# A change to a kernel

A Trainium2 kernel in raw Bass. Each change is traced through the code before it is run; then its result is given, and at the end why.

## The inputs

From the reference program:

~~~python
D_MODEL = 1024
BATCH = 1
SEQ = 128
DEPTH = 4
DEC_BATCH = 1
DEC_SEQ = 512
PAST_LEN = 128
GRID_W = 64
N_MIXERS = 3
N_FNET_LAYERS = (DEPTH + 2) // N_MIXERS
N_POOL_LAYERS = (DEPTH + 1) // N_MIXERS
N_MLA_LAYERS = DEPTH // N_MIXERS
N_FOURIER_GROUPS = 4
FOURIER_GROUP = D_MODEL // N_FOURIER_GROUPS
POOL_WINDOWS = (2, 4, 8, 16)
N_POOL_GROUPS = len(POOL_WINDOWS)
POOL_GROUP = D_MODEL // N_POOL_GROUPS
N_HEADS = 8
QK_NOPE = 128
QK_ROPE = 64
V_HEAD = 128
Q_RANK = 768
KV_RANK = 512
ROPE_AXIS = QK_ROPE // 2
ROPE_BASE = 10000.0
Q_BLOCK = 128
SM_SCALE = (QK_NOPE + QK_ROPE) ** -0.5
D_FF = 2816
CONV_W = 3
N_MOD = 6
EPS = 1e-6
kernel_name = 'hybrid_fnet_pool_mla_diffusion_step'
_drawn_inputs = setup_inputs
def setup_inputs(seed: int = 0) -> dict:
    key = jax.random.key(seed)
    ks = jax.random.split(key, 24)
    def nrm(k, shape, scale):
        return jax.random.normal(k, shape, jnp.float32) * scale
    D = D_MODEL
    return {
        'x_prompt': nrm(ks[0], (BATCH, SEQ, D), 1.0),
        'x_sample': nrm(ks[1], (DEC_BATCH, DEC_SEQ, D), 1.0),
        'cache_ckv': nrm(ks[2], (DEC_BATCH, N_MLA_LAYERS, PAST_LEN, KV_RANK), 1.0),
        'cache_kpe': nrm(ks[3], (DEC_BATCH, N_MLA_LAYERS, PAST_LEN, QK_ROPE), 1.0),
        'c': nrm(ks[4], (DEC_BATCH, D), 1.0),
        'c_ctx': nrm(ks[5], (D,), 1.0),
        'w_ada': nrm(ks[6], (DEPTH, D, N_MOD * D), D ** -0.5),
        'b_ada': nrm(ks[7], (DEPTH, N_MOD * D), 0.02),
        'w_fnet': nrm(ks[8], (N_FNET_LAYERS, D, D), D ** -0.5),
        'w_pool': nrm(ks[9], (N_POOL_LAYERS, N_POOL_GROUPS, POOL_GROUP, POOL_GROUP), POOL_GROUP ** -0.5),
        'pool_scale': 1.0 + nrm(ks[10], (N_POOL_LAYERS, D), 0.1),
        'w_dq': nrm(ks[11], (N_MLA_LAYERS, D, Q_RANK), D ** -0.5),
        'g_q': 1.0 + nrm(ks[12], (N_MLA_LAYERS, Q_RANK), 0.1),
        'w_uq': nrm(ks[13], (N_MLA_LAYERS, Q_RANK, N_HEADS * (QK_NOPE + QK_ROPE)), Q_RANK ** -0.5),
        'w_dkv': nrm(ks[14], (N_MLA_LAYERS, D, KV_RANK + QK_ROPE), D ** -0.5),
        'g_kv': 1.0 + nrm(ks[15], (N_MLA_LAYERS, KV_RANK), 0.1),
        'w_ukv': nrm(ks[16], (N_MLA_LAYERS, KV_RANK, N_HEADS * (QK_NOPE + V_HEAD)), KV_RANK ** -0.5),
        'w_o': nrm(ks[17], (N_MLA_LAYERS, N_HEADS * V_HEAD, D), (N_HEADS * V_HEAD) ** -0.5),
        'w_ffn_in': nrm(ks[18], (DEPTH, D, 2 * D_FF), D ** -0.5),
        'w_ffn_conv': nrm(ks[19], (DEPTH, CONV_W, 2 * D_FF), CONV_W ** -0.5),
        'b_ffn_conv': nrm(ks[20], (DEPTH, 2 * D_FF), 0.02),
        'w_ffn_out': nrm(ks[21], (DEPTH, D_FF, D), D_FF ** -0.5),
        'g_final': 1.0 + nrm(ks[22], (D,), 0.1),
    }
def setup_inputs(seed=0):
    import zlib
    import numpy as np
    out = dict(_drawn_inputs(seed))
    spreads = {}
    factors = {'cache_ckv': 4.129, 'cache_kpe': 7.408, 'g_q': 8.0, 'b_ffn_conv': 2.903}
    for name, (base, spread) in spreads.items():
        noise = np.random.default_rng([zlib.crc32(name.encode()), seed]).standard_normal(out[name].shape)
        drawn = base * np.exp(spread * noise) if base else spread * noise
        out[name] = __import__('jax').numpy.asarray(drawn.astype(out[name].dtype))
    for name, factor in factors.items():
        out[name] = (out[name] * factor).astype(out[name].dtype)
    return out
~~~

## The kernel

This version passes the check below. Parts that the changes do not touch are left out, as marked.

~~~python
from contextlib import ExitStack
import concourse.bass as bass
import numpy as np
from concourse import mybir
P = 128
D = 1024
KC = D // P
CTX, LAT, PAST = 128, 512, 128
GAP = 2
LAT0 = CTX + GAP
LAT1 = LAT0 + LAT
W = LAT1 + GAP
HALF = W // 2
DEPTH = 4
N_MOD = 6
MODS = N_MOD * KC
# ... lines 17 to 19 left out
GROUPS, GROUP = 4, 256
POOL_WINDOWS = (2, 4, 8, 16)
HEADS, NOPE, ROPE, VH = 8, 128, 64, 128
Q_RANK, KV_RANK = 768, 512
QC, RC = Q_RANK // P, KV_RANK // P
SM_SCALE = (NOPE + ROPE) ** -0.5
EPS = 1e-6
UNIT = 1024
SLOTS = 4
KEYS = LAT1 + PAST
KW = KEYS + GAP
KHALF = KW // 2
NK = LAT + PAST
SHALF = NK // 2
KTILES = NK // P
PADW = 8 + CTX + 8 + LAT + 8
# ... lines 36 to 38 left out
CHAN_AT, CTX_AT, SEQ_AT = 0, 2 * GROUP, 2 * GROUP + 130
CTX_COS, CTX_SIN = CTX // 2 + 2, CTX // 2
SEQ_COS, SEQ_SIN = LAT // 2 + 2, LAT // 2
TABLE_COLS = SEQ_AT + 4 * (SEQ_COS + SEQ_SIN)
EVEN_COLS, ODD_COLS = SEQ_COS + CTX_COS, SEQ_SIN + CTX_SIN
FOLDED = 2 * GROUPS + 1
# ... lines 45 to 54 stand in the diff
TABLES_MLA, TABLES_ROPE = 16, 32
EDGE = 8
SPANS = [slice(0, HALF), slice(HALF, W)]
PIECES = [[(0, slice(0, CTX)), (1, slice(LAT0, HALF))], [(1, slice(HALF, LAT1))]]
# ... lines 59 to 74 left out
C_ORDER = (5, 6, 7, 8, 0, 1, 2, 3, 4)
# ... lines 76 to 82 stand in the diff
    units = [("token", 1), ("table", 0), ("table", 1), ("token", 2), ("token", 3), ("table", 2), ("token", 4),
# ... lines 84 to 108 left out
        self.unit = 0
        self.result = 0
# ... lines 111 to 113 left out
        self.rounded = 0
# ... lines 115 to 118 left out
        self.score = 0
# ... lines 120 to 124 left out
def build_backbone(nc, a):
# ... lines 126 to 129 left out
    ds = bass.ds
    n_units = a["stream"].shape[0]
    with ExitStack() as ctx:
        sem = lambda name: ctx.enter_context(nc.semaphore(name))
        pb = lambda name, shape: ctx.enter_context(nc.psum_tensor(name, shape, f32))
        at = [(nc.sbuf_base + 31) // 32 * 32]
        def place(name, shape, dt=f32, offset=None):
            size = 4 * int(np.prod(shape[1:]))
            where = at[0] if offset is None else offset
            if offset is None:
                at[0] += size
            assert where + size <= nc.sbuf_usable_end, name
            return nc.alloc_sbuf_tensor_at(name, shape, dt, offset=where, align_bytes=4)
        x = place("x", [P, KC, W])
        h_at = at[0]
        h_hi, h_lo = place("h_hi", [P, KC, W], f32r), place("h_lo", [P, KC, W], f32r)
        folded = [place(f"folded{p}", [P, FOLDED, EVEN_COLS], f32r, h_at + 4 * KC * W * p) for p in range(2)]
        token_hi, token_lo = (place(f"token_{n}", [P, 5, D], f32r, h_at + 4 * KC * W * p) for p, n in enumerate(("hi", "lo")))
        raw = [place(f"raw{s}", [P, UNIT]) for s in range(SLOTS)]
        w_hi = [place(f"w_hi{s}", [P, UNIT], f32r) for s in range(2)]
        w_lo = [place(f"w_lo{s}", [P, UNIT], f32r) for s in range(2)]
        rows_at = at[0]
        rows = place("rows", [P, 7, W])
        nyquist_raw = place("nyquist_raw", [P, UNIT], f32, rows_at)
        first_products = [place(f"first_products{z}", [P, UNIT], f32, rows_at + 12 * W + 4 * UNIT * z) for z in range(2)]
# ... lines 155 to 157 left out
        ident, ones, perm = place("ident", [P, P]), place("ones", [P, P], f32r), place("perm", [P, P])
# ... lines 159 to 173 left out
        cq_hi = place("cq_hi", [P, QC, W], f32r, g_at)
        cq_lo = place("cq_lo", [P, QC, W], f32r, g_at + 4 * QC * W)
        cache = place("cache", [P, RC + 1, PAST], f32, g_at)
# ... lines 177 to 184 stand in the diff
        tables_at = e_at + 8 * (W + 2) + 4 * W
# ... lines 186 to 191 left out
        ckv_hi, ckv_lo = place("ckv_hi", [P, RC, KW], f32r), place("ckv_lo", [P, RC, KW], f32r)
        kpe_hi, kpe_lo = place("kpe_hi", [P, KW], f32r), place("kpe_lo", [P, KW], f32r)
        v_at = at[0]
        v_hi, v_lo = place("v_hi", [P, 6, 2 * VH], f32r), place("v_lo", [P, 6, 2 * VH], f32r)
        k_hi, k_lo = place("k_hi", [P, KW], f32r), place("k_lo", [P, KW], f32r)
        qpe_hi, qpe_lo = place("qpe_hi", [P, W], f32r), place("qpe_lo", [P, W], f32r)
# ... lines 198 to 221 left out
        tab_cos, tab_sin = row(5), row(6)
        sum_q, rstd_q = row(3), row(4)
        probs = [row(3), row(4)]
        q_raw, q_rot = row(0), row(1)
        acc = [pb("acc0", [P, 2, 512]), pb("acc1", [P, 2, 512])]
        sacc = [pb("sacc0", [P, 2, 512]), pb("sacc1", [P, 2, 512])]
        halves = lambda t: t[:, :, 0:HALF]
        two = lambda ap: ap.rearrange("p (a b) -> p a b", a=2)
# ... lines 230 to 234 left out
        unit_done = [sem(f"unit_done{s}") for s in range(SLOTS)]
        weights_hi = sem("weights_hi")
        result_ready = sem("result_ready")
        result_taken = sem("result_taken")
        result_rounded = sem("result_rounded")
# ... lines 240 to 273 left out
        rope_step = sem("rope_step")
        score_ready = sem("score_ready")
        score_taken = sem("score_taken")
        top_done = sem("top_done")
        bias_done = sem("bias_done")
# ... lines 279 to 283 left out
        latent_ready = sem("latent_ready")
        sum_cleared = sem("sum_cleared")
        conv_padded = sem("conv_padded")
        cached = sem("cached")
# ... lines 288 to 296 left out
        CXS, LTS = slice(0, CTX), slice(LAT0, LAT1)
# ... lines 298 to 303 left out
        def strip(i, size=512):
# ... lines 305 to 311 left out
        def spectrum_pieces(c):
            bank = token_bank(c)
            return [(slice(first, last), bank[:, part, first - EVEN_COLS * part:last - EVEN_COLS * part], z)
                    for part, first, last, z in ((0, 0, SEQ_COS, 1), (0, SEQ_COS, EVEN_COLS, 0),
                                                 (1, EVEN_COLS, EVEN_COLS + SEQ_SIN, 1), (1, EVEN_COLS + SEQ_SIN, W, 0))]
        def seq_table(p, t, odd):
            at_ = SEQ_AT + t * (SEQ_COS + SEQ_SIN)
            return tables[p][:, at_ + SEQ_COS:at_ + SEQ_COS + SEQ_SIN] if odd else tables[p][:, at_:at_ + SEQ_COS]
        def ctx_table(p, odd):
# ... lines 321 to 333 stand in the diff
            n.result += 2 * count
# ... lines 335 to 357 left out
        def _(sp):
            for s in range(SLOTS):
                sp.dma_start(raw[s][:], a["stream"][s]).then_inc(raw_ready[s], 16)
            with sp.Fori(1, n_units // SLOTS) as i:
                for s in range(SLOTS):
                    sp.wait_ge(unit_done[s], i)
# ... lines 364 to 366 left out
        def _(pool):
# ... lines 368 to 375 left out
            def ring(slot, split, size=UNIT, pieces=1):
                cut(slot, split, w_hi[slot % 2][:, 0:size], w_lo[slot % 2][:, 0:size], size, pieces)
# ... lines 378 to 484 left out
        def _(pe):
            n = Counts()
            def product(outs, lhs, rhs, first=True, last=True):
                for half, o in enumerate(outs):
                    for z, (lp, rp) in enumerate(((0, 0), (0, 1), (1, 0))):
                        done = nc.tensor.matmul(o, lhs[lp], rhs[rp][half], start=first and z == 0,
                                                stop=last and z == 2)
                return done
            def token_halves(hi, lo):
                return [[t[:, 0:HALF], t[:, HALF:W]] for t in (hi, lo)]
            def acc_halves(p, size=HALF):
                return [acc[p][:, b, 0:size] for b in range(2)]
            def weights(slot, k, width=P):
                return [w[slot % 2][:, k * width:(k + 1) * width] for w in (w_hi, w_lo)]
            def uses(*units):
                return [(u % SLOTS, u // SLOTS + 1) for u in units]
            def keep_busy(bank, count):
                for _ in range(count):
                    nc.tensor.matmul(bank[:, 0:2 * P], ones[:], ones[:].rearrange("p (a b) -> p a b", a=1).broadcast_to([P, 2, P]),
                                     start=True, stop=True)
# ... lines 505 to 666 left out
            def wait_unit(u):
                pe.wait_ge(unit_done[u % SLOTS], u // SLOTS + 1)
# ... lines 669 to 811 left out
            def rotate(source, out):
                for b in range(2):
                    done = nc.tensor.matmul(out[:, b, 0:HALF], perm[:], source[:, b * HALF:(b + 1) * HALF],
                                            start=True, stop=True)
                done.then_inc(result_ready, 1)
            def unit_product(out, unit, size, rhs, first=True, last=True, k0=0):
                pe.wait_ge(unit_done[unit % SLOTS], unit // SLOTS + 1)
# ... lines 819 to 821 left out
            def latents():
# ... lines 823 to 833 left out
                unit_product(bank_halves(r - n.result), u + 1, 4, h_of, first=False, k0=4).then_inc(result_ready, 1)
# ... lines 835 to 847 left out
                keep_busy(sacc[0][:, 0, :], IDLE_IN_LATENTS)
                pe.wait_ge(result_taken, r)
# ... lines 850 to 952 stand in the diff
                if layer == 0:
# ... lines 954 to 956 left out
                elif kind == "fnet":
# ... lines 958 to 969 left out
        def _(act):
            n = Counts()
            def round_unit(slot, use, hi, size, free=None):
                act.wait_ge(raw_ready[slot], 16 * use)
                if free is not None:
                    act.wait_ge(result_ready, free)
                nc.scalar.activation(hi, raw[slot][:, 0:size], ACT.Copy).then_inc(weights_hi, 1)
            def round_ring(slot, use, free=None, size=UNIT):
                round_unit(slot, use, w_hi[slot % 2][:, 0:size], size, free)
            def take(r, pieces):
                act.wait_ge(result_ready, r + 1)
                for dst, src in pieces:
                    done = nc.scalar.activation(dst, src, ACT.Copy)
                done.then_inc(result_rounded, 1)
# ... lines 984 to 1306 left out
            def mla(layer):
# ... lines 1308 to 1315 left out
                ring = lambda j, free: round_ring((u0 + j) % SLOTS, (u0 + j) // SLOTS + 1, free,
                                                  (LATENT_SIZES + HEAD_SIZES)[j])
                def latent(r, raw_, previous):
# ... lines 1319 to 1322 left out
                    nc.scalar.activation(two(row(SQ)), halves(latent_bank(r - r0)), ACT.Square).then_inc(latent_squared, 1)
# ... lines 1324 to 1330 left out
                act.wait_ge(rope_step, 3)
# ... lines 1332 to 1340 left out
                act.dma_start(a["state_ckv"], ckv_raw[:, :, CXS]).then_inc(stored, 16)
                act.dma_start(a["state_kpe"], kpe_raw[0:ROPE, CXS]).then_inc(stored, 16)
# ... lines 1343 to 1346 left out
                act.wait_ge(cached, 2)
                for m in range(QC):
                    act.wait_ge(latent_normed, RC + m + 1)
                    nc.scalar.activation(cq_hi[:, m, :], cq_raw[:, m, :], ACT.Copy).then_inc(latent_rounded, 1)
                act.wait_ge(stored, 32)
                act.wait_ge(latent_ready, 1 + RC + QC)
# ... lines 1353 to 1362 stand in the diff
                act.wait_ge(result_taken, n.result)
# ... lines 1364 to 1427 stand in the diff
            def load_layer(layer):
# ... lines 1429 to 1462 left out
        def _(dve):
# ... lines 1464 to 1514 left out
            def take(r, rounded, pieces):
                dve.wait_ge(result_rounded, rounded)
                for lo, hi, src in pieces:
                    done = nc.vector.tensor_tensor(lo, src, hi.bitcast(f32), ALU.subtract)
                done.then_inc(result_taken, 1)
# ... lines 1520 to 1935 left out
            def mla(layer):
# ... lines 1937 to 1956 left out
                nc.vector.memset(sum_q, 0.0).then_inc(rope_step, 1)
                dve.wait_ge(rope_step, 2)
# ... lines 1959 to 1963 left out
                nc.vector.tensor_tensor(kpe_sin[:], kpe_sin[:], kpe_cos[:], ALU.add).then_inc(rope_step, 1)
                dve.wait_ge(rope_step, 3)
# ... lines 1966 to 1983 left out
                dve.wait_ge(latent_normed, RC + QC)
                for m in range(QC):
                    lo_part(RC + 2 + m, cq_hi[:, m, :], cq_lo[:, m, :], cq_raw[:, m, :], latent_ready, latent_rounded)
                n.result += 12
# ... lines 1988 to 2085 stand in the diff
                    {"fnet": fnet, "pool": pool_mix, "mla": mla}[kind](layer)
# ... lines 2087 to 2100 left out
def _fourier_units():
# ... lines 2102 to 2104 left out
    def halves(size, cos_cols):
        a = angle(size)
        cos = np.zeros((size, cos_cols))
        cos[:, :size // 2 + 1] = np.cos(a[:, :size // 2 + 1])
        return cos / np.sqrt(size), np.sin(a[:, :size // 2]) / np.sqrt(size)
# ... lines 2110 to 2113 left out
    flat = np.concatenate([*chan.reshape(2, P, GROUP), *halves(CTX, CTX_COS), *seq], 1).astype(np.float32)
# ... lines 2115 to 2162 left out
        for part, (first, count) in enumerate(PARTS):
# ... lines 2164 to 2204 left out
        lo, hi = np.clip(t - w // 2, 0, 2 * EDGE), np.clip(t - w // 2 + w, 0, 2 * EDGE)
# ... lines 2206 to 2242 left out
    ckv = r["out_state_ckv"].transpose(1, 0, 2).reshape(KV_RANK, CTX)
    return (np.ascontiguousarray(y[:, :CTX].T)[None], np.ascontiguousarray(y[:, LAT0:LAT1].T)[None],
            np.ascontiguousarray(ckv.T)[None, None], np.ascontiguousarray(r["out_state_kpe"].T)[None, None])
~~~

## The check

Each version is built for the chip and then run in the instruction-level simulator with its race detector on. The run must end, and the outputs must be finite and agree with the reference within bounds. A version can fail by a data race, a semaphore race, a deadlock, NaN or inf, wrong values, a read of memory that it has not written, or a refusal by the build. The simulator fills memory that was never written with NaN and refuses most reads of bytes that still belong to an earlier tile.

## Change 1, to the kernel above

~~~diff
--- before.py
+++ after.py
@@ -45,10 +45,25 @@
 STAGE1, STAGE2 = 10, FOLDED
 LATENT_SIZES = [UNIT] * RC + [UNIT // 2] * 2 + [UNIT] * QC
 HEAD_SIZES = [RC * P, QC * P, QC * P, RC * 2 * VH, RC * P, QC * P]
-T_RESULTS = [[10, 12, 14, 18, 20], [22, 24, 26, 28, 30]]
-O_RESULTS = [[11, 13, 15, 19, 21], [23, 25, 27, 29, 31]]
-K_RESULTS, QPE_RESULT, Q_RESULTS, ROTATION = [0, 16], 1, [2, 17], 3
-V_RESULT = 4
+def head_results():
+    first = lambda q: [(q, "keys", 0), (q, "turned", 0), (q, "queries", 0)]
+    order = first(0)
+    for q in range(HEADS // 2):
+        order += [(q, "rotated", 0)] + [(q, "values", t) for t in range(6)]
+        for hh in range(2):
+            between = [(q, "keys", 1), (q, "queries", 1)] if hh == 0 else first(q + 1) if q + 1 < HEADS // 2 else []
+            order += [(q, "probs", (hh, 0)), (q, "probs", (hh, 1)), (q, "out", (hh, 0)), (q, "probs", (hh, 2))]
+            order += between[0:1] + [(q, "probs", (hh, 3))]
+            order += between[1:2] + [(q, "out", (hh, 2)), (q, "probs", (hh, 4))]
+            order += between[2:3] + [(q, "out", (hh, 4))]
+    return order
+HEAD_RESULTS = head_results()
+HEAD_ROUNDED = [(q, "turned", 0) if name == "rotated" else (q, name, which)
+                for q, name, which in HEAD_RESULTS if name != "turned"]
+def head_place(q, name, which=0):
+    return HEAD_RESULTS.index((q, name, which))
+def head_rounded(q, name, which=0):
+    return HEAD_ROUNDED.index((q, name, which)) + 1
 Q_TILES = [(LAT0 + P * t, LAT0, SHALF, 2) for t in range(4)] + [(0, 0, CTX, 1)]
 FIRST_LOADS = 16 * 2
 SMALL_LOADS = 16 * 4
@@ -76,7 +91,7 @@
 TABLE_UNITS = 3
 WIDE = 32
 IDLE_BEFORE_STATISTICS, IDLE_BEFORE_FFN = 34, {0: 48, 1: 56, 3: 36}
-IDLE_IN_LATENTS, IDLE_IN_HEAD = 22, (0, 0, 7, 12, 7)
+IDLE_IN_LATENTS, IDLE_IN_HEAD = 22, 7
 def first_units():
     pe = lambda *units: [("pe", u) for u in units]
     dve = lambda *units: [("dve", u) for u in units]
@@ -177,8 +192,8 @@
         tail = g_at + 8 * QC * W
         ckv_raw = place("ckv_raw", [P, RC, W], f32, tail)
         q_hi, q_lo = place("q_hi", [P, W], f32r, tail), place("q_lo", [P, W], f32r, tail + 4 * W)
-        pt_hi = place("pt_hi", [P, KTILES, P], f32r, tail + 8 * W)
-        pt_lo = place("pt_lo", [P, KTILES, P], f32r, tail + 8 * W + 4 * NK)
+        pt_hi = place("pt_hi", [P, 2, NK], f32r, tail + 8 * W)
+        h_both = place("h_both", [P, 2 * KC, W], f32r, h_at)
         e_at = at[0]
         conv = [place(f"conv{j}", [P, W + 2], f32, e_at + 4 * (W + 2) * j) for j in range(2)]
         gated = place("gated", [P, W], f32, e_at + 8 * (W + 2))
@@ -321,13 +336,16 @@
             return tables[p][:, CTX_AT + odd * CTX_COS:CTX_AT + CTX_COS + odd * CTX_SIN]
         def stage2_size(j):
             return EVEN_COLS if j <= GROUPS else ODD_COLS
+        def pt_lo(q, hh):
+            last = q == HEADS // 2 - 1 and hh == 1
+            return cq_lo[:, 0:2, 0:NK] if last else h_both[:, KC - 1:2 * KC:KC, 0:NK]
         def transposed_pieces(dst, src, tiles):
-            flat = lambda z0, z1: dst[:, z0:z1, :].rearrange("p a b -> p (a b)")
             if tiles == 1:
-                return [(flat(0, 1), src[:, 0, 0:P])]
-            return [(flat(0, 4), src[:, 0, :]), (flat(4, 5), src[:, 1, 0:P])]
-        def head_out(dst, i, h2, hh, q0):
-            return dst[:, ds(4 * i + 2 * h2 + hh, 1), q0:q0 + P].rearrange("p o t -> p (o t)")
+                return [(dst[:, 0:P], src[:, 0, 0:P])]
+            return [(dst[:, 0:4 * P], src[:, 0, :]), (dst[:, 4 * P:5 * P], src[:, 1, 0:P])]
+        def head_out(dst, q, hh, t):
+            q0 = Q_TILES[t][0]
+            return dst[:, 2 * q + hh, q0:q0 + (2 * P if t < 4 else P)]
         def after_ffn_in(n, layer, count):
             n.unit += 4 * count if ada_in_ffn(layer) else 2 * count
             n.split += 2 * count
@@ -850,103 +868,124 @@
                 statistics(sum_q)
                 n.result, n.unit = r, u
             def attention():
-                with pe.Fori(0, 2) as i:
-                    for h2 in range(2):
-                        r = n.result + 64 * i + 32 * h2
-                        s = n.score + 20 * i + 10 * h2
-                        use = lambda j: n.unit // SLOTS + 3 * i + (6 * h2 + j) // SLOTS + 1
-                        slot = lambda j: (6 * h2 + j) % SLOTS
-                        def accumulator(index):
-                            pe.wait_ge(result_taken, r + index - 1)
-                            return index % 2
-                        def project_unit(index, j, size, half, source, ready=None, ready_from=0):
-                            pe.wait_ge(unit_done[slot(j)], use(j))
-                            p = accumulator(index)
-                            for k in range(size):
-                                if ready is not None:
-                                    pe.wait_ge(ready, ready_from + k + 1)
-                                done = product(acc_halves(p, half), weights(slot(j), k),
-                                               [[c[:, k, 0:half], c[:, k, half:2 * half]] for c in source],
-                                               k == 0, k == size - 1)
-                            done.then_inc(result_ready, 1)
-                        def values(t):
-                            p = accumulator(V_RESULT + t)
-                            first = [0, LAT0, LAT0 + P, LAT0 + 2 * P, LAT0 + 3 * P, LAT1][t]
-                            for k in range(RC):
-                                done = product([acc[p][:, 0, 0:2 * VH]],
-                                               [c[:, k, first:first + P] for c in (ckv_hi, ckv_lo)],
-                                               [[w] for w in weights(slot(3), k, 2 * VH)], k == 0, k == RC - 1)
-                            done.then_inc(result_ready, 1)
-                        def scores(hh, t):
-                            q0, k0, width, banks = Q_TILES[t]
-                            b = (5 * hh + t) % 2
-                            head_rows = slice(ROPE * hh, ROPE * hh + ROPE)
-                            if t == 0:
-                                pe.wait_ge(result_taken, r + Q_RESULTS[hh] + 1)
-                                pe.wait_ge(rope_step, 3 + (2 * i + h2 + 1) * 3)
-                            pe.wait_ge(score_taken, s + 5 * hh + t + 1)
-                            keys = lambda src, rows_: [[src_[rows_, k0 + width * z:k0 + width * (z + 1)]
-                                                        for z in range(banks)] for src_ in src]
-                            out = [sacc[b][:, z, 0:width] for z in range(banks)]
-                            product(out, [q[:, q0:q0 + P] for q in (q_hi, q_lo)],
-                                    keys((k_hi, k_lo), slice(0, P)), True, False)
-                            product(out, [q[head_rows, q0:q0 + P] for q in (qpe_hi, qpe_lo)],
-                                    keys((kpe_hi, kpe_lo), head_rows), False, True
-                                    ).then_inc(score_ready, 1)
-                        def transpose(hh, t):
-                            q0, k0, width, banks = Q_TILES[t]
-                            pe.wait_ge(score_taken, s + 5 * hh + t + 3)
-                            p = accumulator(T_RESULTS[hh][t])
-                            for z in range(width * banks // P):
-                                done = nc.tensor.transpose(acc[p][:, z // 4, (z % 4) * P:(z % 4 + 1) * P],
-                                                           probs[(5 * hh + t) % 2][:, z * P:(z + 1) * P], ident[:])
-                            done.then_inc(result_ready, 1)
-                        def weigh(hh, t):
-                            q0, k0, width, banks = Q_TILES[t]
-                            tiles = width * banks // P
-                            pe.wait_ge(result_taken, r + T_RESULTS[hh][t] + 1)
-                            p = accumulator(O_RESULTS[hh][t])
-                            for z in range(tiles):
-                                v = z + 1 if t < 4 else 0
-                                done = product([acc[p][:, 0, 0:P]],
-                                               [vv[:, v, hh * VH:(hh + 1) * VH] for vv in (v_hi, v_lo)],
-                                               [[pt[:, z, :]] for pt in (pt_hi, pt_lo)],
-                                               z == 0, z == tiles - 1)
-                            done.then_inc(result_ready, 1)
-                        cq, ckv = (cq_hi, cq_lo), (ckv_hi, ckv_lo)
-                        if h2 == 0:
-                            pe.wait_ge(cached, 2)
-                            pe.wait_ge(latent_ready, 1 + RC)
-                        project_unit(K_RESULTS[0], 0, RC, KHALF, ckv)
-                        project_unit(QPE_RESULT, 1, QC, HALF, cq, latent_ready, 1 + RC)
-                        project_unit(Q_RESULTS[0], 2, QC, HALF, cq)
-                        p = accumulator(ROTATION)
-                        pe.wait_ge(result_taken, r + QPE_RESULT + 1)
-                        rotate(q_raw, acc[p])
-                        pe.wait_ge(unit_done[slot(3)], use(3))
-                        for t in range(6):
-                            values(t)
-                            if t in (1, 3):
-                                scores(0, t // 2)
-                        for t in range(3):
-                            transpose(0, t)
-                            scores(0, t + 2)
-                            weigh(0, t)
-                        project_unit(K_RESULTS[1], 4, RC, KHALF, ckv)
-                        project_unit(Q_RESULTS[1], 5, QC, HALF, cq)
-                        transpose(0, 3)
-                        scores(1, 0)
-                        weigh(0, 3)
-                        transpose(0, 4)
-                        scores(1, 1)
-                        weigh(0, 4)
-                        for t in range(5):
-                            transpose(1, t)
-                            if t < 3:
-                                scores(1, t + 2)
-                            keep_busy(acc[1][:, 1, :], IDLE_IN_HEAD[t])
-                            weigh(1, t)
-                n.result += 128
+                r = n.result
+                cq, ckv = (cq_hi, cq_lo), (ckv_hi, ckv_lo)
+                def accumulator(index):
+                    pe.wait_ge(result_taken, r + index - 1)
+                    return index % 2
+                def project_unit(q, name, which, j, size, half, source, ready=None, ready_from=0):
+                    u = n.unit + len(HEAD_SIZES) * q + j
+                    wait_unit(u)
+                    p = accumulator(head_place(q, name, which))
+                    for k in range(size):
+                        if ready is not None:
+                            pe.wait_ge(ready, ready_from + k + 1)
+                        done = product(acc_halves(p, half), weights(u % SLOTS, k),
+                                       [[c[:, k, 0:half], c[:, k, half:2 * half]] for c in source],
+                                       k == 0, k == size - 1)
+                    done.then_inc(result_ready, 1)
+                def keys(q, hh):
+                    project_unit(q, "keys", hh, 4 * hh, RC, KHALF, ckv)
+                def turned(q):
+                    project_unit(q, "turned", 0, 1, QC, HALF, cq, *((latent_ready, 1 + RC) if q == 0 else ()))
+                def queries(q, hh):
+                    project_unit(q, "queries", hh, 2 + 3 * hh, QC, HALF, cq)
+                def values(q, t):
+                    u = n.unit + len(HEAD_SIZES) * q + 3
+                    if t == 0:
+                        wait_unit(u)
+                    p = accumulator(head_place(q, "values", t))
+                    first = [0, LAT0, LAT0 + P, LAT0 + 2 * P, LAT0 + 3 * P, LAT1][t]
+                    for k in range(RC):
+                        done = product([acc[p][:, 0, 0:2 * VH]],
+                                       [c[:, k, first:first + P] for c in (ckv_hi, ckv_lo)],
+                                       [[w] for w in weights(u % SLOTS, k, 2 * VH)], k == 0, k == RC - 1)
+                    done.then_inc(result_ready, 1)
+                def scores(q, hh, t):
+                    q0, k0, width, banks = Q_TILES[t]
+                    b = (5 * hh + t) % 2
+                    head_rows = slice(ROPE * hh, ROPE * hh + ROPE)
+                    if t == 0:
+                        pe.wait_ge(result_taken, r + head_place(q, "queries", hh) + 1)
+                        pe.wait_ge(rope_step, 3 + (q + 1) * 3)
+                    pe.wait_ge(score_taken, n.score + 10 * q + 5 * hh + t + 1)
+                    of_keys = lambda src, rows_: [[src_[rows_, k0 + width * z:k0 + width * (z + 1)]
+                                                   for z in range(banks)] for src_ in src]
+                    out = [sacc[b][:, z, 0:width] for z in range(banks)]
+                    product(out, [q_[:, q0:q0 + P] for q_ in (q_hi, q_lo)],
+                            of_keys((k_hi, k_lo), slice(0, P)), True, False)
+                    product(out, [q_[head_rows, q0:q0 + P] for q_ in (qpe_hi, qpe_lo)],
+                            of_keys((kpe_hi, kpe_lo), head_rows), False, True
+                            ).then_inc(score_ready, 1)
+                def transpose(q, hh, t):
+                    q0, k0, width, banks = Q_TILES[t]
+                    pe.wait_ge(score_taken, n.score + 10 * q + 5 * hh + t + 3)
+                    p = accumulator(head_place(q, "probs", (hh, t)))
+                    for z in range(width * banks // P):
+                        done = nc.tensor.transpose(acc[p][:, z // 4, (z % 4) * P:(z % 4 + 1) * P],
+                                                   probs[(5 * hh + t) % 2][:, z * P:(z + 1) * P], ident[:])
+                    done.then_inc(result_ready, 1)
+                def weigh(q, hh, t):
+                    size = 2 if t < 4 else 1
+                    tiles = KTILES if t < 4 else 1
+                    pe.wait_ge(result_taken, r + head_place(q, "probs", (hh, t + size - 1)) + 1)
+                    p = accumulator(head_place(q, "out", (hh, t)))
+                    for z in range(tiles):
+                        v = z + 1 if t < 4 else 0
+                        done = product([acc[p][:, 0, 0:size * P]],
+                                       [vv[:, v, hh * VH:(hh + 1) * VH] for vv in (v_hi, v_lo)],
+                                       [[pt[:, 0:size, z * P:(z + 1) * P]] for pt in (pt_hi, pt_lo(q, hh))],
+                                       z == 0, z == tiles - 1)
+                    done.then_inc(result_ready, 1)
+                def idle_before(q, hh, t):
+                    index = head_place(q, "out", (hh, t))
+                    pe.wait_ge(result_taken, r + index - 1)
+                    keep_busy(acc[index % 2][:, 1, :], IDLE_IN_HEAD)
+                pe.wait_ge(cached, 2)
+                pe.wait_ge(latent_ready, 1 + RC)
+                keys(0, 0)
+                turned(0)
+                queries(0, 0)
+                for q in range(HEADS // 2):
+                    last = q == HEADS // 2 - 1
+                    p = accumulator(head_place(q, "rotated"))
+                    pe.wait_ge(result_taken, r + head_place(q, "turned") + 1)
+                    rotate(q_raw, acc[p])
+                    for t in range(6):
+                        values(q, t)
+                        if t in (1, 3):
+                            scores(q, 0, t // 2)
+                    for hh in range(2):
+                        transpose(q, hh, 0)
+                        scores(q, hh, 2)
+                        transpose(q, hh, 1)
+                        scores(q, hh, 3)
+                        weigh(q, hh, 0)
+                        transpose(q, hh, 2)
+                        scores(q, hh, 4)
+                        if hh == 0:
+                            keys(q, 1)
+                        elif not last:
+                            keys(q + 1, 0)
+                        transpose(q, hh, 3)
+                        if hh == 0:
+                            queries(q, 1)
+                        elif not last:
+                            turned(q + 1)
+                        else:
+                            idle_before(q, hh, 2)
+                        weigh(q, hh, 2)
+                        transpose(q, hh, 4)
+                        if hh == 0:
+                            scores(q, 1, 0)
+                        elif not last:
+                            queries(q + 1, 0)
+                        else:
+                            idle_before(q, hh, 4)
+                        weigh(q, hh, 4)
+                        if hh == 0:
+                            scores(q, 1, 1)
+                n.result += len(HEAD_RESULTS)
                 n.score += 40
                 n.unit += 24
             for layer, kind in enumerate(MIXERS):
@@ -1353,10 +1392,8 @@
                 n.result += 12
                 n.unit += 12
                 nc.scalar.preload_act_table(ACT.Exp)
-                with act.Fori(0, 2) as i:
-                    for h2 in range(2):
-                        attend(i, h2)
-                n.result += 128
+                attend()
+                n.result += len(HEAD_RESULTS)
                 n.unit += 24
                 n.score += 40
                 act.wait_ge(result_ready, n.result)
@@ -1364,64 +1401,77 @@
                 act.dma_start(cond[:], a["cond"]).then_inc(cond_loaded, 16)
                 modulated(layer)
                 project_last(KC, (layer, SH2, SC2), before_ffn(n.unit + KC))
-            def attend(i, h2):
-                r = n.result + 64 * i + 32 * h2
-                s = n.score + 20 * i + 10 * h2
-                def ring(j, free):
-                    at_ = 6 * h2 + j
-                    round_ring(at_ % SLOTS, n.unit // SLOTS + 3 * i + at_ // SLOTS + 1, free,
-                               HEAD_SIZES[j] if j < 6 else UNIT)
-                def exponentials(hh, t):
+            def attend():
+                r = n.result
+                def ring(q, j, free):
+                    u = n.unit + len(HEAD_SIZES) * q + j
+                    round_ring(u % SLOTS, u // SLOTS + 1, r + head_place(*free) + 1, HEAD_SIZES[j] if j < 6 else UNIT)
+                def bank_of(*result):
+                    return acc[head_place(*result) % 2]
+                def exponentials(q, hh, t):
                     q0, k0, width, banks = Q_TILES[t]
                     b = (5 * hh + t) % 2
-                    act.wait_ge(bias_done, s + 5 * hh + t + 1)
+                    act.wait_ge(bias_done, n.score + 10 * q + 5 * hh + t + 1)
                     nc.scalar.activation(
                         probs[b][:, 0:width * banks].rearrange("p (a b) -> p a b", a=banks),
                         sacc[b][:, 0:banks, 0:width], ACT.Exp, bias=negtop[:, b:b + 1], scale=SM_SCALE,
                         accum_out=total[:, b:b + 1]).then_inc(exp_done, 1)
-                def take_transposed(hh, t):
+                def take_transposed(q, hh, t):
                     q0, k0, width, banks = Q_TILES[t]
-                    index = T_RESULTS[hh][t]
-                    take(r + index, transposed_pieces(pt_hi, acc[index % 2], width * banks // P))
-                def take_out(hh, t):
-                    index = O_RESULTS[hh][t]
-                    take(r + index, [(head_out(h_hi, i, h2, hh, Q_TILES[t][0]), acc[index % 2][:, 0, 0:P])])
-                def take_keys(hh):
-                    p = K_RESULTS[hh] % 2
-                    take(r + K_RESULTS[hh], [(k_hi[:].rearrange("p (a b) -> p a b", a=2), acc[p][:, :, 0:KHALF])])
-                def take_queries(hh):
-                    take(r + Q_RESULTS[hh], [(two(q_hi[:]), halves(acc[Q_RESULTS[hh] % 2]))])
-                ring(2, r + K_RESULTS[0] + 1)
-                take_keys(0)
-                ring(3, r + QPE_RESULT + 1)
-                take_queries(0)
-                act.wait_ge(rope_step, 5 + (2 * i + h2) * 3)
-                nc.scalar.activation(qpe_hi[:], q_rot, ACT.Copy).then_inc(result_rounded, 1)
-                ring(4, r + Q_RESULTS[0] + 1)
-                for t in range(6):
-                    take(r + V_RESULT + t, [(v_hi[:, t, :], acc[t % 2][:, 0, 0:2 * VH])])
-                    if t in (2, 4):
-                        exponentials(0, t // 2 - 1)
-                ring(5, r + V_RESULT + 6)
-                for t in range(3):
-                    take_transposed(0, t)
-                    exponentials(0, t + 2)
-                    take_out(0, t)
-                take_keys(1)
-                ring(6, r + K_RESULTS[1] + 1)
-                take_queries(1)
-                ring(7, r + Q_RESULTS[1] + 1)
-                take_transposed(0, 3)
-                exponentials(1, 0)
-                take_out(0, 3)
-                take_transposed(0, 4)
-                exponentials(1, 1)
-                take_out(0, 4)
-                for t in range(5):
-                    take_transposed(1, t)
-                    if t < 3:
-                        exponentials(1, t + 2)
-                    take_out(1, t)
+                    take(r + head_place(q, "probs", (hh, t)),
+                         transposed_pieces(pt_hi[:, t % 2, :], bank_of(q, "probs", (hh, t)), width * banks // P))
+                def take_out(q, hh, t):
+                    size = 2 * P if t < 4 else P
+                    take(r + head_place(q, "out", (hh, t)),
+                         [(head_out(h_hi, q, hh, t), bank_of(q, "out", (hh, t))[:, 0, 0:size])])
+                def take_keys(q, hh):
+                    take(r + head_place(q, "keys", hh), [(k_hi[:].rearrange("p (a b) -> p a b", a=2),
+                                                          bank_of(q, "keys", hh)[:, :, 0:KHALF])])
+                def take_queries(q, hh):
+                    take(r + head_place(q, "queries", hh), [(two(q_hi[:]), halves(bank_of(q, "queries", hh)))])
+                ring(0, 2, (0, "keys", 0))
+                take_keys(0, 0)
+                ring(0, 3, (0, "turned"))
+                take_queries(0, 0)
+                for q in range(HEADS // 2):
+                    last = q == HEADS // 2 - 1
+                    act.wait_ge(rope_step, 5 + q * 3)
+                    nc.scalar.activation(qpe_hi[:], q_rot, ACT.Copy).then_inc(result_rounded, 1)
+                    ring(q, 4, (q, "queries", 0))
+                    for t in range(6):
+                        take(r + head_place(q, "values", t), [(v_hi[:, t, :], bank_of(q, "values", t)[:, 0, 0:2 * VH])])
+                        if t in (2, 4):
+                            exponentials(q, 0, t // 2 - 1)
+                    ring(q, 5, (q, "values", 5))
+                    for hh in range(2):
+                        take_transposed(q, hh, 0)
+                        exponentials(q, hh, 2)
+                        take_transposed(q, hh, 1)
+                        exponentials(q, hh, 3)
+                        take_out(q, hh, 0)
+                        take_transposed(q, hh, 2)
+                        exponentials(q, hh, 4)
+                        if hh == 0:
+                            take_keys(q, 1)
+                            ring(q, 6, (q, "keys", 1))
+                        elif not last:
+                            take_keys(q + 1, 0)
+                            ring(q + 1, 2, (q + 1, "keys", 0))
+                        take_transposed(q, hh, 3)
+                        if hh == 0:
+                            take_queries(q, 1)
+                            ring(q, 7, (q, "queries", 1))
+                        elif not last:
+                            ring(q + 1, 3, (q + 1, "turned"))
+                        take_out(q, hh, 2)
+                        take_transposed(q, hh, 4)
+                        if hh == 0:
+                            exponentials(q, 1, 0)
+                        elif not last:
+                            take_queries(q + 1, 0)
+                        take_out(q, hh, 4)
+                        if hh == 0:
+                            exponentials(q, 1, 1)
             def activate_cond(loads):
                 act.wait_ge(cond_loaded, loads)
                 nc.scalar.activation(cond[:], cond[:], ACT.Silu).then_inc(cond_ready, 1)
@@ -1988,98 +2038,110 @@
                 n.unit += 12
                 for t in (top, total):
                     nc.vector.memset(t[:], 0.0).then_inc(score_taken, 1)
-                with dve.Fori(0, 2) as i:
-                    for h2 in range(2):
-                        attend(i, h2)
-                n.result += 128
-                n.rounded += 4 * 31
+                attend()
+                n.result += len(HEAD_RESULTS)
+                n.rounded += len(HEAD_ROUNDED)
                 n.unit += 24
                 n.score += 40
                 clear_sum()
                 project_last(KC, mod_gate(layer, G1), (layer, SH2, SC2))
-            def attend(i, h2):
-                r = n.result + 64 * i + 32 * h2
-                s = n.score + 20 * i + 10 * h2
-                rounded = n.rounded + 62 * i + 31 * h2
-                ropes = 3 + (2 * i + h2) * 3
-                def take_keys(hh, count):
-                    take(None, rounded + count, [(k_lo[:].rearrange("p (a b) -> p a b", a=2),
-                                                  k_hi[:].rearrange("p (a b) -> p a b", a=2),
-                                                  acc[K_RESULTS[hh] % 2][:, :, 0:KHALF])])
-                def take_queries(hh, count):
-                    take(None, rounded + count, [(two(q_lo[:]), two(q_hi[:]), halves(acc[Q_RESULTS[hh] % 2]))])
-                def maximum(hh, t):
+            def attend():
+                r, rounded = n.result, n.rounded
+                def bank_of(*result):
+                    return acc[head_place(*result) % 2]
+                def take_keys(q, hh):
+                    take(None, rounded + head_rounded(q, "keys", hh), [(k_lo[:].rearrange("p (a b) -> p a b", a=2),
+                                                                       k_hi[:].rearrange("p (a b) -> p a b", a=2),
+                                                                       bank_of(q, "keys", hh)[:, :, 0:KHALF])])
+                def take_turned(q):
+                    dve.wait_ge(result_ready, r + head_place(q, "turned") + 1)
+                    nc.vector.tensor_copy(two(q_raw), halves(bank_of(q, "turned"))).then_inc(result_taken, 1)
+                def take_queries(q, hh):
+                    take(None, rounded + head_rounded(q, "queries", hh),
+                         [(two(q_lo[:]), two(q_hi[:]), halves(bank_of(q, "queries", hh)))])
+                def maximum(q, hh, t):
                     q0, k0, width, banks = Q_TILES[t]
                     b = (5 * hh + t) % 2
-                    k = s + 5 * hh + t + 1
+                    k = n.score + 10 * q + 5 * hh + t + 1
                     dve.wait_ge(score_ready, k)
                     nc.vector.tensor_reduce(top[:, b:b + 1], sacc[b][:, 0:banks, 0:width], AX.XY, ALU.max
                                             ).then_inc(top_done, 1)
                     dve.wait_ge(top_done, k)
                     nc.vector.tensor_scalar(negtop[:, b:b + 1], top[:, b:b + 1], -SM_SCALE, None, ALU.mult
                                             ).then_inc(bias_done, 1)
-                def normalise(hh, t):
+                def normalise(q, hh, t):
                     q0, k0, width, banks = Q_TILES[t]
                     b = (5 * hh + t) % 2
-                    k = s + 5 * hh + t + 1
+                    k = n.score + 10 * q + 5 * hh + t + 1
                     dve.wait_ge(exp_done, k)
                     nc.vector.reciprocal(inverse[:, b:b + 1], total[:, b:b + 1]).then_inc(inverse_done, 1)
                     dve.wait_ge(inverse_done, k)
                     pr = probs[b][:, 0:width * banks]
                     nc.vector.tensor_scalar(pr, pr, inverse[:, b:b + 1], None, ALU.mult).then_inc(score_taken, 1)
-                def take_transposed(hh, t):
+                def take_transposed(q, hh, t):
                     q0, k0, width, banks = Q_TILES[t]
                     tiles = width * banks // P
-                    index = T_RESULTS[hh][t]
-                    take(None, rounded + index, [(lo, hi, src) for (lo, src), (hi, _) in zip(
-                        transposed_pieces(pt_lo, acc[index % 2], tiles),
-                        transposed_pieces(pt_hi, acc[index % 2], tiles))])
-                def take_out(hh, t):
-                    index = O_RESULTS[hh][t]
-                    q0 = Q_TILES[t][0]
-                    take(None, rounded + index, [(head_out(h_lo, i, h2, hh, q0), head_out(h_hi, i, h2, hh, q0),
-                                                  acc[index % 2][:, 0, 0:P])])
-                take_keys(0, 1)
-                dve.wait_ge(result_ready, r + QPE_RESULT + 1)
-                nc.vector.tensor_copy(two(q_raw), halves(acc[1])).then_inc(result_taken, 1)
-                take_queries(0, 2)
-                dve.wait_ge(result_ready, r + ROTATION + 1)
-                nc.vector.tensor_tensor(two(q_rot), halves(acc[1]), two(tab_sin), ALU.mult).then_inc(result_taken, 1)
-                nc.vector.tensor_tensor(q_raw, q_raw, tab_cos, ALU.mult).then_inc(rope_step, 1)
-                dve.wait_ge(result_taken, r + ROTATION + 1)
-                dve.wait_ge(rope_step, ropes + 1)
-                nc.vector.tensor_tensor(q_rot, q_rot, q_raw, ALU.add).then_inc(rope_step, 1)
-                dve.wait_ge(result_rounded, rounded + 3)
-                nc.vector.tensor_tensor(qpe_lo[:], q_rot, qpe_hi[:].bitcast(f32), ALU.subtract).then_inc(rope_step, 1)
-                for t in range(6):
-                    take(None, rounded + V_RESULT + t, [(v_lo[:, t, :], v_hi[:, t, :], acc[t % 2][:, 0, 0:2 * VH])])
-                    if t == 1:
-                        maximum(0, 0)
-                    if t == 3:
-                        normalise(0, 0)
-                        maximum(0, 1)
-                for t in range(3):
-                    take_transposed(0, t)
-                    normalise(0, t + 1)
-                    maximum(0, t + 2)
-                    take_out(0, t)
-                take_keys(1, K_RESULTS[1])
-                take_queries(1, Q_RESULTS[1])
-                normalise(0, 4)
-                take_transposed(0, 3)
-                maximum(1, 0)
-                take_out(0, 3)
-                normalise(1, 0)
-                take_transposed(0, 4)
-                maximum(1, 1)
-                take_out(0, 4)
-                for t in range(5):
-                    take_transposed(1, t)
-                    if t < 4:
-                        normalise(1, t + 1)
-                    if t < 3:
-                        maximum(1, t + 2)
-                    take_out(1, t)
+                    bank = bank_of(q, "probs", (hh, t))
+                    take(None, rounded + head_rounded(q, "probs", (hh, t)), [(lo, hi, src) for (lo, src), (hi, _) in zip(
+                        transposed_pieces(pt_lo(q, hh)[:, t % 2, :], bank, tiles),
+                        transposed_pieces(pt_hi[:, t % 2, :], bank, tiles))])
+                def take_out(q, hh, t):
+                    size = 2 * P if t < 4 else P
+                    take(None, rounded + head_rounded(q, "out", (hh, t)),
+                         [(head_out(h_lo, q, hh, t), head_out(h_hi, q, hh, t), bank_of(q, "out", (hh, t))[:, 0, 0:size])])
+                take_keys(0, 0)
+                take_turned(0)
+                take_queries(0, 0)
+                for q in range(HEADS // 2):
+                    last = q == HEADS // 2 - 1
+                    bank = bank_of(q, "rotated")
+                    dve.wait_ge(result_ready, r + head_place(q, "rotated") + 1)
+                    nc.vector.tensor_tensor(two(q_rot), halves(bank), two(tab_sin), ALU.mult).then_inc(result_taken, 1)
+                    nc.vector.tensor_tensor(q_raw, q_raw, tab_cos, ALU.mult).then_inc(rope_step, 1)
+                    dve.wait_ge(result_taken, r + head_place(q, "rotated") + 1)
+                    dve.wait_ge(rope_step, 3 + q * 3 + 1)
+                    nc.vector.tensor_tensor(q_rot, q_rot, q_raw, ALU.add).then_inc(rope_step, 1)
+                    dve.wait_ge(result_rounded, rounded + head_rounded(q, "turned"))
+                    nc.vector.tensor_tensor(qpe_lo[:], q_rot, qpe_hi[:].bitcast(f32), ALU.subtract).then_inc(rope_step, 1)
+                    for t in range(6):
+                        take(None, rounded + head_rounded(q, "values", t),
+                             [(v_lo[:, t, :], v_hi[:, t, :], bank_of(q, "values", t)[:, 0, 0:2 * VH])])
+                        if t == 1:
+                            maximum(q, 0, 0)
+                        if t == 3:
+                            normalise(q, 0, 0)
+                            maximum(q, 0, 1)
+                    for hh in range(2):
+                        take_transposed(q, hh, 0)
+                        normalise(q, hh, 1)
+                        maximum(q, hh, 2)
+                        take_transposed(q, hh, 1)
+                        normalise(q, hh, 2)
+                        maximum(q, hh, 3)
+                        take_out(q, hh, 0)
+                        take_transposed(q, hh, 2)
+                        normalise(q, hh, 3)
+                        maximum(q, hh, 4)
+                        if hh == 0:
+                            take_keys(q, 1)
+                        elif not last:
+                            take_keys(q + 1, 0)
+                        take_transposed(q, hh, 3)
+                        normalise(q, hh, 4)
+                        if hh == 0:
+                            take_queries(q, 1)
+                        elif not last:
+                            take_turned(q + 1)
+                        take_out(q, hh, 2)
+                        take_transposed(q, hh, 4)
+                        if hh == 0:
+                            maximum(q, 1, 0)
+                        elif not last:
+                            take_queries(q + 1, 0)
+                        take_out(q, hh, 4)
+                        if hh == 0:
+                            normalise(q, 1, 0)
+                            maximum(q, 1, 1)
             nc.vector.memset(eps[:], EPS).then_inc(setup_done, 1)
             for layer, kind in enumerate(MIXERS):
                 if layer:
~~~

### Trace

1. Hunks in order.
- Constants: the index tables become `HEAD_RESULTS`, `HEAD_ROUNDED` and two lookups.
- `IDLE_IN_HEAD` becomes 7.
- SBUF: `pt_hi` becomes `[P, 2, NK]`, the `pt_lo` tensor goes, and `h_both` overlays `h_hi` and `h_lo`.
- Helpers: `pt_lo(q, hh)`, `transposed_pieces`, `head_out` (256 columns for t < 4).
- PE: attention is unrolled, weighs query tiles in pairs, and starts the next pair's keys, turned and queries during hh = 1.
- ACT and DVE: `attend()` is unrolled to match. Counts become `len(...)`.

2. Result numbering. For q = 0: keys 0, turned 1, queries 2, rotated 3, values 4–9.
- hh = 0: probs 10, 11, out 12, probs 13, keys 14, probs 15, queries 16, out 17, probs 18, out 19.
- hh = 1: 20, 21, out 22, probs 23, keys(1) 24, probs 25, turned(1) 26, out 27, probs 28, queries(1) 29, out 30. Rotated(1) is 31.

The period is 28. For q = 3, rotated is 87, values 88–93, hh = 0 94–103, hh = 1 104–111. The total is 112, which is even, so the parity after the layer is kept. All three printed engines add `len(HEAD_RESULTS)`.

3. Does each engine's program order equal that list? PE in hh = 1 issues transpose 0, 1, weigh 0, transpose 2, `keys(q + 1, 0)`, transpose 3, `turned(q + 1)`, weigh 2, transpose 4, `queries(q + 1, 0)`, weigh 4: 20 to 30 in order. DVE takes in the same order, with `take_turned(q + 1)` between probs 3 and out 2. ACT skips turned and adds one rounding at `qpe_hi`. `HEAD_ROUNDED` drops turned and renames rotated to turned, so it has 108 entries; q = 0 gives keys 1, queries 2, turned 3, values 4–9, matching ACT. DVE adds 108. The numbering agrees.

4. PSUM reuse. `accumulator(index)` waits `r + index - 1`, meaning index − 2 was taken by DVE. A DVE take follows ACT's rounding, except for turned and rotated, whose banks ACT does not read, so all readers are done. Turned(1) at 26 uses acc[0], queries(1) at 29 acc[1], and readers use `bank_of`, which has the same parity. Rotated 31 waits 30, so queries 29 has left acc[1].

5. Is the paired `weigh` ordered after both tiles? Out 0 (12) waits for taken `11 + 1 = 12`: probs 0 and 1 are both taken. Out 2 (17) waits 16, covering probs 13 and 15. Out 4 (19) waits 19. The moving operand is `pt[:, 0:size, z*P:(z+1)*P]`, 2 × 128, into 256 columns of one bank; `keep_busy` already gives a `[P, 2, P]` operand to a 256-column output. Overwrites: probs 2 refills slot 0 only at result 13, and `take` waits 14, which PE reaches after weigh 12. The TensorE page of the Trainium skill says matmuls complete in program order, so this wait covers weigh's reads. Probs 4 (18) follows out 2 (17); hh = 1 probs 0 (20) follows out 4 (19).

6. Space for `pt_hi`: 2 × 640 × 4 = 5120 bytes from `tail + 8 * W` (5152), ending at 10272, inside `ckv_raw`'s 4 × 644 × 4 = 10304. That is the span the two old tensors used.

7. Where does `pt_lo` live? `KC-1:2*KC:KC` is 7:16:8, rows 7 and 15: row 7 of `h_hi` and row 7 of `h_lo`. Does a head output land there early? `head_out` writes row `2 * q + hh`, which is 7 only for q = 3, hh = 1, and there `pt_lo` switches to `cq_lo[:, 0:2, 0:NK]`. The last `cq_lo` reader is `queries(3, 1)`, result 100. The first DVE write there is for probs 104, waited through `result_rounded`, after ACT waited on PE's 105th count. Row 7's last `pt_lo` reader is weigh(3, 0, 4), result 103; ACT's write of out 0 there is result 106. Both are ordered. The latent products that read h lie before the attention results on PE.

8. Do leftovers in row 7 hurt? Outputs cover columns 0–127 and 130–641. Columns 128 and 129 now keep finite low parts where old h values stayed. They are gap tokens and a matmul keeps columns apart. How later code treats gap columns is left out, but those columns never held attention output before either.

9. Overwriting keys and queries early. `keys(q + 1, 0)` comes after `scores(q, 1, 4)` on PE, and ACT writes `k_hi` only after result 24. `k_lo` follows by rounding. `q_hi` changes after 29. `q_raw` is rewritten by `take_turned(q + 1)`; its old readers were the rotate (waited as rotated) and DVE's own rope steps, all completed through `rope_step`. V is rewritten after result 32, past out 30.

10. Rope counts: three before attention, three per q. ACT waits `5 + q * 3`, DVE `3 + q * 3 + 1`, PE `3 + (q + 1) * 3`: for q = 0, 5, 4, 6, each reachable; for q = 3, 14, 13, 15.

11. Probability buffers. Score k = 5 uses probs[1], last used by k = 3; `exponentials(q, 1, 0)` follows `take_transposed(q, 0, 3)`, so PE has read it. k = 6 follows the take of tile 4. On DVE, maximum k always follows normalise k − 2: before maximum 5 comes normalise 4, before maximum 6 normalise 5. So `negtop` and `total` are free.

12. Could three engines lock? At 10–19: transpose 0 needs normalise 0, done during values. Scores 2 then lets DVE run maximum 2 and ACT exponential 2. Transpose 1 needs normalise 1, which DVE does before maximum 2. Out 12 needs probs 1 taken, which needs only maximum 2. Normalise 3 needs exponential 3, after maximum 3, whose scores precede weigh 0. Normalise 4 needs exponential 4, which ACT issues before `take_keys`. Scores(1, 0) needs taken 17 and normalise 3. Scores(1, 1) follows weigh 4, and DVE's maximum(1, 1) follows `take_out`. The hh = 1 path repeats this, and q = 3 merely lacks `between`. No cycle appears.

13. Weight slots: unit u + 2 shares a slot with u. Rings 2–7 free on keys 0, turned, queries 0, values 5, keys 1, queries 1, the users of units 0–5. Rings for q + 1 free on that pair's keys and turned. The unit order is unchanged; the Pool loop is left out.

14. Idle matmuls: out 109 and 111 use acc[1] bank 1. The waits 108 and 110 mean 107 and 109 were taken, so no reader is in that bank.

15. Forecast: no fault stands. The riskiest access is DVE's `pt_lo` writes in h row 7, closed by `return cq_lo[:, 0:2, 0:NK] if last else ...` and the result waits. What remains is Pool and other left-out lines that might use old names or counts.

Verdict before the run: it passes the check (chance of passing: 87 in 100).

### Result

The version read memory that it had not written, or went out of bounds.

~~~text
RuntimeError: Attempt to read data for sbuf tensor h_hi_50 (id: 7) accessed memory that's potentially conflicting with
  - h_both_97 (line 157, 
~~~

## Why change 1 failed

Another version passed the same check. Against the failing version:

~~~diff
--- before.py
+++ after.py
@@ -157,7 +157,8 @@
             return nc.alloc_sbuf_tensor_at(name, shape, dt, offset=where, align_bytes=4)
         x = place("x", [P, KC, W])
         h_at = at[0]
-        h_hi, h_lo = place("h_hi", [P, KC, W], f32r), place("h_lo", [P, KC, W], f32r)
+        h_both = place("h_both", [P, 2 * KC, W], f32r)
+        h_hi, h_lo = h_both[:, 0:KC, :], h_both[:, KC:2 * KC, :]
         folded = [place(f"folded{p}", [P, FOLDED, EVEN_COLS], f32r, h_at + 4 * KC * W * p) for p in range(2)]
         token_hi, token_lo = (place(f"token_{n}", [P, 5, D], f32r, h_at + 4 * KC * W * p) for p, n in enumerate(("hi", "lo")))
         raw = [place(f"raw{s}", [P, UNIT]) for s in range(SLOTS)]
@@ -192,8 +193,7 @@
         tail = g_at + 8 * QC * W
         ckv_raw = place("ckv_raw", [P, RC, W], f32, tail)
         q_hi, q_lo = place("q_hi", [P, W], f32r, tail), place("q_lo", [P, W], f32r, tail + 4 * W)
-        pt_hi = place("pt_hi", [P, 2, NK], f32r, tail + 8 * W)
-        h_both = place("h_both", [P, 2 * KC, W], f32r, h_at)
+        pt_hi = place("pt_hi", [P, 2, W], f32r, tail + 8 * W)
         e_at = at[0]
         conv = [place(f"conv{j}", [P, W + 2], f32, e_at + 4 * (W + 2) * j) for j in range(2)]
         gated = place("gated", [P, W], f32, e_at + 8 * (W + 2))
@@ -336,13 +336,15 @@
             return tables[p][:, CTX_AT + odd * CTX_COS:CTX_AT + CTX_COS + odd * CTX_SIN]
         def stage2_size(j):
             return EVEN_COLS if j <= GROUPS else ODD_COLS
+        def key_tile(z):
+            return slice(LAT0 + z * P, LAT0 + (z + 1) * P) if z < 4 else CXS
         def pt_lo(q, hh):
             last = q == HEADS // 2 - 1 and hh == 1
-            return cq_lo[:, 0:2, 0:NK] if last else h_both[:, KC - 1:2 * KC:KC, 0:NK]
+            return cq_lo[:, 0:2, :] if last else h_both[:, KC - 1:2 * KC:KC, :]
         def transposed_pieces(dst, src, tiles):
             if tiles == 1:
-                return [(dst[:, 0:P], src[:, 0, 0:P])]
-            return [(dst[:, 0:4 * P], src[:, 0, :]), (dst[:, 4 * P:5 * P], src[:, 1, 0:P])]
+                return [(dst[:, key_tile(0)], src[:, 0, 0:P])]
+            return [(dst[:, LTS], src[:, 0, :]), (dst[:, CXS], src[:, 1, 0:P])]
         def head_out(dst, q, hh, t):
             q0 = Q_TILES[t][0]
             return dst[:, 2 * q + hh, q0:q0 + (2 * P if t < 4 else P)]
@@ -934,7 +936,7 @@
                         v = z + 1 if t < 4 else 0
                         done = product([acc[p][:, 0, 0:size * P]],
                                        [vv[:, v, hh * VH:(hh + 1) * VH] for vv in (v_hi, v_lo)],
-                                       [[pt[:, 0:size, z * P:(z + 1) * P]] for pt in (pt_hi, pt_lo(q, hh))],
+                                       [[pt[:, 0:size, key_tile(z)]] for pt in (pt_hi, pt_lo(q, hh))],
                                        z == 0, z == tiles - 1)
                     done.then_inc(result_ready, 1)
                 def idle_before(q, hh, t):
~~~

The message names a read of `h_hi` that meets `h_both`, the tensor placed at `h_at` over `h_hi` and `h_lo`. The deciding rule is in the printed check: most reads of bytes that still belong to another tensor are refused.

`pt_lo` returns `h_both[:, KC - 1:2 * KC:KC, 0:NK]`. DVE therefore writes columns 0–639 of row 7 in both halves under the name `h_both`. Later `head_out` rewrites row 7 for q = 3, hh = 1, but only `dst[:, 2 * q + hh, q0:q0 + (2 * P if t < 4 else P)]`: columns 130–641 and 0–127. Columns 128 and 129 stay with `h_both`. The likely refused read is the output projection over whole halves of `h_hi`; its lines are left out, and the message gives neither instruction nor columns.

The repair makes `h_hi` and `h_lo` views of one `h_both`, and `LTS` and `CXS` limit the probability writes to exactly the columns that heads rewrite. The first removes the conflict of names; the second keeps the gap out of the scratch. The bytes are finite and a product keeps columns apart. How later code uses the gap columns is left out, and the version was not run on a chip.

The trace in hindsight. Step 8 reached the place and closed it wrongly: "Columns 128 and 129 now keep finite low parts where old h values stayed." It asked only whether the numbers hurt, and assumed that finite leftovers are harmless to the check. Under which name those bytes were last written was not asked, although the check refuses most reads of bytes that still belong to an earlier tensor.

The printed code showed it: `h_both = place("h_both", [P, 2 * KC, W], f32r, h_at)` is a separate allocation, `0:NK` covers 128 and 129, `head_out` skips them, and `token_halves` shows operands spanning `t[:, 0:HALF]` and `t[:, HALF:W]`. Before the change only `h_hi` and `h_lo` held those columns during attention.

Step 7 proved the order of the writes and reads, which is sound, but order does not return ownership. Step 15 named the right access but closed it by the switch to `cq_lo` and the result waits, neither of which gives columns 128 and 129 back to `h_hi`; its "no fault stands" is therefore false. The recounted indices (112 results, 108 roundings, outputs 109 and 111) hold.

To carry over. When scratch is laid over a live buffer under a second allocated name, list the columns the scratch writes and those rewritten under the first name before its next full-width read; with any remainder, gap columns included, this check refuses most such reads.
